# A change to a kernel

A Trainium2 kernel in Tile. Each change is traced through the code before it is run; then its result is given, and at the end why.

## The inputs

From the reference program:

~~~python
D_MODEL = 1024
BATCH = 1
SEQ = 256
DEPTH = 2
N_HEADS = 8
HEAD_DIM = 64
ATTN_WIDTH = N_HEADS * HEAD_DIM
CONV_WIDTH = 512
CONV_K = 31
DILATED_GROUPS = ((128, 1), (512, 4), (2048, 16))
BLK = 128
ROPE_THETA = 10000.0
N_EXPERT_GROUPS = 4
EXPERTS_PER_GROUP = 8
N_EXPERTS = N_EXPERT_GROUPS * EXPERTS_PER_GROUP
EXPERT_FF = 512
TOP_K_IN_GROUP = 2
MOE_BLOCK = 128
PLE_DIM = 256
EPS = 1e-6
NEG_INF = -1e30
W_IN_SPLITS = (ATTN_WIDTH, 2 * ATTN_WIDTH, 3 * ATTN_WIDTH,
               3 * ATTN_WIDTH + CONV_WIDTH, 3 * ATTN_WIDTH + 2 * CONV_WIDTH,
               3 * ATTN_WIDTH + 2 * CONV_WIDTH + D_MODEL)
W_IN_COLS = 3 * ATTN_WIDTH + 2 * CONV_WIDTH + 2 * D_MODEL
DEPTH_2 = 1
D_RNN = 1344
LRU_BLOCKS = 4
LRU_BLOCK_W = D_RNN // LRU_BLOCKS
CONV_W = 4
LRU_C = 8.0
N_HEADS_2 = 16
N_KV_GROUPS = 4
HEADS_PER_GROUP = N_HEADS_2 // N_KV_GROUPS
CMP_BLOCK = 32
CMP_STRIDE = 16
SEL_BLOCK = 64
N_SELECT = 16
WINDOW = 512
PHI_HIDDEN = 256
Q_BLOCK = 32
SEL_FORCED = 1e4
def setup_inputs(seed=0):
    out = dict(first_inputs(seed))
    for name, value in second_inputs(seed + 1).items():
        if name != "x":
            out[name + "_2"] = value
    return out
def setup_inputs(seed=0):
    import zlib
    import numpy as np
    out = dict(_drawn_inputs(seed))
    spreads = {}
    factors = {'b_route_group': 2.852,
     'gate_a_b_2': 8.0,
     'gate_x_b_2': 4.384,
     'phi_k_pe_2': 8.0,
     'phi_v_pe_2': 3.797,
     'q_norm_2': 8.0,
     'kc_norm_2': 8.0,
     'ks_norm_2': 8.0,
     'kw_norm_2': 8.0}
    for name, (base, spread) in spreads.items():
        noise = np.random.default_rng([zlib.crc32(name.encode()), seed]).standard_normal(out[name].shape)
        drawn = base * np.exp(spread * noise) if base else spread * noise
        out[name] = __import__('jax').numpy.asarray(drawn.astype(out[name].dtype))
    for name, factor in factors.items():
        out[name] = (out[name] * factor).astype(out[name].dtype)
    return out
~~~

## The kernel

This version passes the check below. Parts that the changes do not touch are left out, as marked.

~~~python
import math
from contextlib import ExitStack
import numpy as np
import concourse.bass as bass
import concourse.tile as tile
from concourse import mybir
from concourse._compat import with_exitstack
F32 = mybir.dt.float32
F32R = mybir.dt.float32r
I32 = mybir.dt.int32
U32 = mybir.dt.uint32
AF = mybir.ActivationFunctionType
ALU = mybir.AluOpType
AX = mybir.AxisListType
PSUM = bass.MemoryType.PSUM
DRAM = bass.MemoryType.DRAM
P = 128
T = 256
D = 1024
KD = D // P
# ... lines 21 to 25 left out
NE = 32
EF = 512
CAP = 32
NQ = NE // 4
# ... lines 30 to 32 left out
D_RNN = 1344
NX = 11
NH2 = 16
NG = 4
NC_ = 15
BIG = 1e30
MR_BUFS = 15
WP, WQ = 4, 3
NACC = 4
RING0, RING1 = 15, 20
SPLIT, SPLIT1 = "DP", "PD"
KR = 2
NG1 = 2
NY = 1
# ... lines 47 to 53 stand in the diff
C_COLS = 1408 + 64
FLEN = 512
def _consts():
    c = np.zeros((P, C_COLS), np.float32)
    c[:, C_ID:C_ID + P] = np.eye(P)
    c[:, C_J:C_J + P] = np.eye(P)[::-1]
    inv = np.power(np.float32(10000.0), -np.arange(0, HD, 2, dtype=np.float32) / np.float32(HD)).astype(np.float32)
    ang = np.arange(T, dtype=np.float32)[None, :] * inv[:, None]
    c[:, C_COS:C_COS + T] = np.tile(np.cos(ang), (4, 1))
    c[:, C_SIN:C_SIN + T] = np.tile(np.sin(ang), (4, 1))
    def lnmult(q, k):
        d = q[:, None] - k[None, :]
        cnt = (d <= 128) * 1 + ((d % 4 == 0) & (d <= 512)) + ((d % 16 == 0) & (d <= 2048))
        cnt = np.where(d >= 0, cnt, 0)
        return np.where(cnt > 0, 8.0 * np.log(np.maximum(cnt, 1)), -8.0 * BIG)
    c[:, C_MASK:C_MASK + P] = lnmult(np.arange(P), np.arange(P))
    c[:, C_MASK + P:C_MASK + 3 * P] = lnmult(P + np.arange(P), np.arange(T))
    i = np.arange(P)
    c[:, C_TRI:C_TRI + P] = (i[:, None] < i[None, :])
    c[:, C_ONE:C_ONE + P] = 1.0
    c[:, C_IOTA:C_IOTA + 64] = np.arange(64)[None, :]
    return c
def _buckets():
    c = np.zeros((33, FLEN), np.float32)
    dist = 255 - np.arange(FLEN)
    dd = np.maximum(dist, 0)
    df = np.maximum(dd.astype(np.float32), np.float32(1.0))
    large = 16 + (np.log(df / np.float32(16)) / np.float32(math.log(8.0)) * np.float32(16)).astype(np.int32)
    large = np.minimum(large, 31)
    b = np.where(dd < 16, dd, large)
    b = np.where(dist < 0, 32, b)
    c[b, np.arange(FLEN)] = 1.0
    return c
VEC, RV, NV = {}, {}, {}
BIGW = ["x", "p", "w_in", "w_attn_out", "w_conv_out", "w_out", "w_route_group", "w_route_expert", "b_route_group",
        "b_route_expert", "w_exp_gate", "w_exp_up", "w_exp_down", "w_ple_proj", "w_ple_gate", "norm_final",
        "w_in_2", "gate_a_w_2", "gate_x_w_2", "phi_k_w1_2", "phi_k_w2_2", "phi_v_w1_2", "phi_v_w2_2", "rel_bias_2",
        "proj_a_2", "proj_b_2", "w_out_2", "w_mlp_in_2", "w_mlp_out_2"]
def host_arrays(inp):
    out = {k: inp[k] for k in BIGW}
    out["consts"] = _consts()
    out["buck"] = _buckets()
    def cols(reg, items, p):
        got, n = [], 0
        for key, v in items:
            m = np.ascontiguousarray(v).reshape(-1, p).T
            reg[key] = n
            n += m.shape[1]
            got.append(m)
        return np.ascontiguousarray(np.concatenate(got, 1))
    it = []
# ... lines 105 to 110 stand in the diff
    it.append((("norm_mlp_2", 0), inp["norm_mlp_2"][0]))
    out["vec"] = cols(VEC, it, P)
    out["rv"] = cols(RV, [(nm, inp[nm][0]) for nm in ("gate_a_b_2", "gate_x_b_2", "lru_lambda_2")], RW)
    it = [(nm, np.concatenate([inp[nm][0]] * 2)) for nm in ("q_norm_2", "ks_norm_2", "kw_norm_2", "kc_norm_2")]
    it += [(nm, inp[nm][0]) for nm in ("phi_k_pe_2", "phi_v_pe_2")]
    it += [(nm, np.pad(inp[nm][0].reshape(-1, D_RNN), ((0, 0), (0, NX * P - D_RNN)))) for nm in ("conv_w_2", "conv_b_2")]
    out["nv"] = cols(NV, it, P)
    return out
class Kern:
    def __init__(self, ctx, tc, a, out):
        self.tc, self.nc, self.a, self.out, self.ctx = tc, tc.nc, a, out, ctx
        self.uid = 0
        self.nlo = 0
        self.split_by = SPLIT
        ec = ctx.enter_context
        self.cp = ec(tc.tile_pool(name="cp", bufs=1))
        self.wp = ec(tc.tile_pool(name="wp", bufs=WP))
        self.wq = ec(tc.tile_pool(name="wq", bufs=WQ))
        self.sm = ec(tc.tile_pool(name="sm", bufs=2))
        self.acc = ec(tc.tile_pool(name="acc", bufs=NACC, space=PSUM))
        self.aux = ec(tc.tile_pool(name="aux", bufs=8 - NACC, space=PSUM))
        self.hp = ec(tc.tile_pool(name="hp", bufs=3))
        self.loads, self.gates = [], ()
        self.dr = ec(tc.tile_pool(name="dr", bufs=1, space=DRAM))
    def n(self, s="t"):
        self.uid += 1
        return f"{s}_{self.uid}"
    def ps(self, pool=None):
        return (pool or self.acc).tile([P, 512], F32, tag="ps", name=self.n("ps"))
    def h8(self, dt=F32):
        return self.hp.tile([P, 2 * D], dt, tag="h8", name=self.n("h8"))
    def new_hT(self, get=None):
        self.hT = [(get or self.h8)(F32R).rearrange("p (k t) -> p k t", k=KD) for _ in range(2)]
    def new_hn(self):
        self.hn = self.h8().rearrange("p (t d) -> p t d", t=2)
    def slot(self, dt=F32):
        return self.mr.tile([P, 2 * D], dt, tag="mw", name=self.n("mw"))
    def held(self, dt=F32):
        t = self.slot(dt)
        self.nc.gpsimd.memset(t[:, 0:1].bitcast(F32), 0.0)
        return t
    def mm(self, out, lhsT, rhs, start, stop):
        return self.nc.tensor.matmul(out, lhsT, rhs, start=start, stop=stop)
# ... lines 154 to 158 left out
    def split(self, hi, lo, src):
        self.nc.scalar.copy(hi, src)
        self.nc.vector.tensor_tensor(lo, src, hi.bitcast(F32), op=ALU.subtract)
    def wload(self, src, kp, nk, ncol, perm=None, p0=0):
        nc = self.nc
        raw = self.wp.tile([P, 1024], F32, tag="raw", name=self.n("raw"))
        ps = slice(p0, p0 + kp)
        v = raw[ps, :nk * ncol].rearrange("p (k n) -> p k n", k=nk)
        if isinstance(src, list):
            h = kp // len(src)
            for i, sr in enumerate(src):
                nc.sync.dma_start(v[i * h:(i + 1) * h], sr)
        elif isinstance(src, tuple):
            w = ncol // len(src)
            for i, sr in enumerate(src):
                nc.sync.dma_start(v[:, :, i * w:(i + 1) * w], sr)
        else:
# ... lines 176 to 182 stand in the diff
            hv, lv = hi[ps, :nk * ncol], lo[ps, :nk * ncol]
            nc.scalar.copy(hv, raw[ps, :nk * ncol])
            self.sub(lv, raw[ps, :nk * ncol], hv)
        else:
            f = lambda t: t[:, :nk * ncol].rearrange("p (k s h j) -> p k s h j", k=nk, s=2, h=4)
            g = v.rearrange("p k (h s j) -> p k s h j", h=4, s=2)
            for s in range(2):
                nc.scalar.copy(f(hi)[:, :, s], g[:, :, s])
                self.sub(f(lo)[:, :, s], g[:, :, s], f(hi)[:, :, s])
        r = "p (k n) -> p k n"
        return (hi[ps, :nk * ncol].rearrange(r, k=nk), lo[ps, :nk * ncol].rearrange(r, k=nk))
    def wsrc(self, w, c0, ncol, kp, r0, nk):
        return w[r0:r0 + kp * nk, c0:c0 + ncol].rearrange("(k p) n -> p k n", p=kp)
    def ws(self, w, c0, ncol, M, act, sink, kp=P, nkp=4, perm=None, nk=None, src=None, tail=0):
        nk = nk or w.shape[0] // kp
        nc_ = ncol // M
        ps = self.ps()
        pv = ps[:M, :nc_ * T].rearrange("p (c t) -> p c t", c=nc_)
        parts = [(k0, min(nkp, nk - k0)) for k0 in range(0, nk, nkp)] + [(nk, 1)] * (tail > 0)
        for k0, n_k in parts:
            if k0 == nk:
                wv = self.wload(self.wsrc(w, c0, ncol, tail, nk * kp, 1), tail, 1, ncol, p0=P - tail)
            elif src is None:
                wv = self.wload(self.wsrc(w, c0, ncol, kp, k0 * kp, n_k), kp, n_k, ncol, perm)
            else:
                wv = self.wload(src(k0, n_k), kp, n_k, ncol, perm)
            last = k0 == parts[-1][0]
            for c in range(nc_):
                for n, (i, j) in enumerate(((0, 0), (0, 1), (1, 0))):
                    for k in range(n_k):
                        kk = k0 + k
                        self.mm(pv[:, c], wv[i][:, k, c * M:(c + 1) * M], act(j, kk), c == 0 and kk == 0 and n == 0,
                                last and c == nc_ - 1 and k == n_k - 1 and n == 2)
        sink(c0 // ncol, pv)
    def as_(self, w, c0, ncol, act, sink, nkp=2):
        nk = w.shape[0] // P
        pss = [self.ps() for _ in range(2)]
        for k0 in range(0, nk, nkp):
            wv = self.wload(self.wsrc(w, c0, ncol, P, k0 * P, nkp), P, nkp, ncol)
            for tt in range(2):
                for k in range(nkp):
                    kk = k0 + k
                    for n, (j, i) in enumerate(((0, 0), (0, 1), (1, 0))):
                        self.mm(pss[tt][:, :ncol], act(j, kk)[:, tt * P:(tt + 1) * P], wv[i][:, k, :],
                                kk == 0 and n == 0, kk == nk - 1 and n == 2)
        for tt in range(2):
# ... lines 229 to 234 left out
    def sq_part(self, i, src, c0, cw, tag="ss", vector=False):
# ... lines 236 to 238 left out
        for tt in range(2):
            junk = self.sm.tile([P, 512], F32, tag="junk", bufs=1, name=self.n("junk"))
            xs, acc = src[:, tt, c0:c0 + cw], self.ss[:, i, tt:tt + 1]
            if vector:
                nc.vector.tensor_tensor_reduce(out=junk[:, :cw], in0=xs, in1=xs, scale=1.0, scalar=0.0, op0=ALU.mult, op1=ALU.add, accum_out=acc)
            else:
                nc.scalar.activation(junk[:, :cw], xs, AF.Square, accum_out=acc)
    def ssq(self, n):
# ... lines 247 to 250 left out
        self.rstd(r, self.ss[:, 0], 1.0 / D, 2)
        return r
    def row(self, r):
        nc = self.nc
        dg = self.sm.tile([P, 512], F32, tag="junk", bufs=1, name=self.n("dg"))
        ps = self.ps(self.aux)
        for tt in range(2):
            nc.vector.tensor_scalar_mul(dg[:, tt * P:(tt + 1) * P], self.ident, r[:, tt:tt + 1])
            self.mm(ps[:, tt * P:(tt + 1) * P], self.ones, dg[:, tt * P:(tt + 1) * P], True, True)
        return ps
    def row_sb(self, r):
        rb = self.sm.tile([P, T], F32, tag="rB", bufs=1, name=self.n("rB"))
        self.nc.scalar.copy(rb, self.row(r)[:, :T])
# ... lines 264 to 271 stand in the diff
            ps = self.ps(self.aux)
            if plus is not None:
                parts = [(j, tt) for j in range(2) for tt in range(2)]
                for n in range(2):
                    for j, tt in parts:
                        w = plus[:, tt, j * P:(j + 1) * P] if n else src[:, tt, kds[j] * P:(kds[j] + 1) * P]
                        self.mm(ps[:, j * T + tt * P:j * T + (tt + 1) * P], w, self.ident, n == 0 and j + tt == 0, n == 1 and j + tt == 2)
            for j, kd in enumerate(kds if plus is None else ()):
                for tt in range(2):
                    self.turned = nc.tensor.transpose(ps[:, j * T + tt * P:j * T + (tt + 1) * P], src[:, tt, kd * P:(kd + 1) * P], self.ident)
            for j, kd in enumerate(kds):
                pj, g = ps[:, j * T:(j + 1) * T], self.vec[:, gcol + kd:gcol + kd + 1]
                if dst is not None:
                    if j == 0:
                        nc.vector.tensor_scalar_mul(dst[:, kd, :], pj, g)
                    else:
                        nc.scalar.activation(dst[:, kd, :], pj, AF.Copy, scale=g)
                else:
                    nc.scalar.activation(self.hT[0][:, kd, :], pj, AF.Copy, scale=g)
                    nc.vector.scalar_tensor_tensor(self.hT[1][:, kd, :], pj, g, self.hT[0][:, kd, :].bitcast(F32),
                                                   op0=ALU.mult, op1=ALU.subtract)
    def setup(self):
        nc, a, cp = self.nc, self.a, self.cp
        self.x = cp.tile([P, 2, D], F32, name="x")
        xs = a["x"][0].rearrange("(t p) d -> p t d", p=P)
        for i in range(4):
            nc.sync.dma_start(self.x[:, :, i * 256:(i + 1) * 256], xs[:, :, i * 256:(i + 1) * 256])
# ... lines 299 to 303 left out
        self.ident = cst[:, C_ID:C_ID + P]
# ... lines 305 to 320 left out
        g = VEC["norm_mix_2", 0]
        gf = VEC["norm_final", 0]
        nc.vector.tensor_tensor(self.vec[:, g:g + KD], self.vec[:, g:g + KD], self.vec[:, gf:gf + KD], op=ALU.mult)
        for l in range(DEPTH):
            w0 = VEC["w_dw", l]
            nc.vector.tensor_scalar_mul(self.vec[:, w0:w0 + 4 * CK], self.vec[:, w0:w0 + 4 * CK], 0.5)
            g0 = VEC["ln_conv_g", l]
            nc.vector.tensor_scalar_mul(self.vec[:, g0:g0 + 8], self.vec[:, g0:g0 + 8], 0.5)
    def layer(self, l):
# ... lines 330 to 334 left out
        if l == 0:
            self.new_hT()
            self.turn(self.x, VEC["norm_mix", l])
# ... lines 338 to 342 left out
        self.loads, self.ahead, self.gates = [], [], AHEAD
        with tc.tile_pool(name=f"d1_{l}", bufs=1) as dp:
            self.split_by = SPLIT1
            s8 = self.slot
# ... lines 347 to 356 left out
            w0, bd = VEC["w_dw", l], VEC["b_dw", l]
            def sink_cg(c, ps):
# ... lines 359 to 361 left out
                nc.scalar.activation(th, th, AF.Tanh, scale=0.5)
# ... lines 363 to 366 left out
            for i in range(2):
                self.ws(w_in, 2048 + 256 * i, 256, P, act, sink_cg)
                if l == 0 and i == 1:
                    with tc.issue_after(self.loads[5].ins):
# ... lines 371 to 373 left out
                self.ws(w_in, 1536 + 256 * i, 256, P, act, sink_cu)
# ... lines 375 to 381 left out
            def norm_silu():
                pm = self.ps(self.aux)
                for c in range(4):
                    self.mm(pm[:, :T], self.ones512, cacc[:, c, :], c == 0, c == 3)
# ... lines 386 to 388 left out
                pcol = self.ps(self.aux)
                for tt in range(2):
                    for c in range(4):
                        self.mm(pcol[:, tt:tt + 1], thc[:, c, tt * P:(tt + 1) * P], self.ones[:, 0:1], c == 0, c == 3)
# ... lines 393 to 395 left out
                g0 = VEC["ln_conv_g", l]
                b0 = VEC["ln_conv_b", l]
# ... lines 398 to 413 left out
            for grp in range(2):
                for nm, base in (("q", 0), ("k", 512)):
                    def sink_r(c, ps, key=(nm, grp)):
# ... lines 417 to 424 left out
                    self.ws(w_in, base + 256 * grp, 256, P, act, sink_r, perm=True)
            self.as_(w_in, 1024, 512, act, lambda tt, ps: nc.scalar.activation(v[:, tt, :], ps, AF.Copy, scale=r[:, tt:tt + 1]))
# ... lines 427 to 433 left out
            nm_ = dp.tile([P, NH, 2], F32, name="nm")
            den = dp.tile([P, NH, 2], F32, name="den")
            rows = ((0, 0, P), (1, P, T))
            for hp in range(NH // 2):
                if hp == 3:
                    cv = norm_silu()
                hs = (2 * hp, 2 * hp + 1)
                g = hp // 2
                q1, q2 = qk["q", g]
                k1, k2 = qk["k", g]
                pss = [self.ps(self.aux) for _ in hs]
                for tt, o, n in rows:
                    for i, (qq, kk) in enumerate(((q1, k1), (q2, k2))):
                        for j, h in enumerate(hs):
                            r = 32 * (h % 4)
                            self.mm(pss[j][:, o:o + n], qq[r:r + 32, tt * P:(tt + 1) * P], kk[r:r + 32, :n], i == 0, i == 1)
                ss = []
                for j, h in enumerate(hs):
                    s = part((2 * hp + j) % 4)
                    for tt, o, n in rows:
                        nc.vector.tensor_tensor_reduce(out=s[:, o:o + n], in0=pss[j][:, o:o + n], in1=self.mask[:, o:o + n], scale=-0.125,
                                                       scalar=3e38, op0=ALU.add, op1=ALU.min, accum_out=nm_[:, h, tt:tt + 1])
                    for tt, o, n in rows:
                        nc.scalar.activation(s[:, o:o + n], s[:, o:o + n], AF.Exp, bias=nm_[:, h, tt:tt + 1], scale=-1.0,
                                             accum_out=den[:, h, tt:tt + 1])
                    ss.append(s)
# ... lines 460 to 462 left out
                for j, h in enumerate(hs):
                    s = ss[j]
                    for tt, o, n in rows:
                        nc.scalar.activation(s[:, o:o + n], s[:, o:o + n], AF.Copy, scale=den[:, h, tt:tt + 1])
                    pt = self.ps(self.aux)
                    for b in range(3):
                        nc.tensor.transpose(pt[:, b * P:(b + 1) * P], s[:, b * P:(b + 1) * P], self.ident)
                    pT = dB[:, 1024 + 512 * j:1024 + 512 * j + 3 * P]
                    nc.scalar.copy(pT, pt[:, :3 * P])
                    pTs.append(pT)
                po = self.ps(self.aux)
                for j, h in enumerate(hs):
                    self.mm(po[64 * j:64 * j + 64, 0:T], v[:, 0, h * HD:(h + 1) * HD], pTs[j][:, 0:T], True, False)
                for j, h in enumerate(hs):
                    self.mm(po[64 * j:64 * j + 64, P:T], v[:, 1, h * HD:(h + 1) * HD], pTs[j][:, T:T + P], False, True)
                self.split(oT[0][:, hp, :], oT[1][:, hp, :], po[:, :T])
            def sink_g(c, ps):
                c -= 10
                dst = tha if c < 4 else thb
                d = dst[:, 2 * (c % 4):2 * (c % 4) + 2, :]
                nc.vector.tensor_tensor(d, ps, rB2, op=ALU.mult)
                nc.scalar.activation(d, d, AF.Tanh, scale=0.5)
            for i in range(8):
                self.ws(w_in, 2560 + 256 * i, 256, P, act, sink_g)
# ... lines 487 to 491 left out
            bo = VEC["b_conv_out", l]
# ... lines 493 to 500 left out
            for i in range(4):
                self.ws(a["w_attn_out"][l], 256 * i, 256, P, lambda j, k: oT[j][:, k, :], sink_a)
            for i in range(4):
                self.ws(a["w_conv_out"][l], 256 * i, 256, P, lambda j, k: cv[j][:, k, :], sink_b)
            for i in range(4):
                cs = slice(i * 256, (i + 1) * 256)
                def sink_o(tt, ps, cs=cs):
                    xs = self.x[:, tt, cs]
                    nc.vector.scalar_tensor_tensor(xs, ps, 0.5, xs, op0=ALU.mult, op1=ALU.add)
                self.as_(a["w_out"][l], i * 256, 256, lambda j, k: mg[j][:, k, :], sink_o, 4)
                if i == 0:
                    self.xT = self.h8().rearrange("p (k t) -> p k t", k=KD)
                self.turn(self.x, VEC["norm_ffn", l], dst=self.xT, kps=(i,))
                self.sq_part(i, self.x, i * 256, 256)
    def route(self, l, mp):
        nc, a = self.nc, self.a
        wr = mp.tile([P, KD, 36], F32, name="wr")
# ... lines 518 to 520 left out
        bg, be = a["b_route_group"], a["b_route_expert"]
# ... lines 522 to 531 left out
        gE, e2 = E2[:, :, :, 0], E2[:, :, :, 1]
        posm = mp.tile([P, 2, NE], F32, name="posm")
# ... lines 534 to 538 left out
        pls = [self.ps(self.aux) for _ in range(2)]
        def logits(ks):
            for k in ks:
                for tt in range(2):
                    self.mm(pls[tt][:, :36], self.xT[:, k, tt * P:(tt + 1) * P], wr[:, k, :], k == 0, k == KD - 1)
        logits(range(KR))
        with self.tc.issue_after(self.turned.ins):
            logits(range(KR, KD))
        for tt in range(2):
# ... lines 548 to 550 left out
        self.xq = self.h8()
        for tt in range(2):
# ... lines 553 to 558 left out
        for tt in range(2):
# ... lines 560 to 563 left out
        nc.vector.tensor_tensor(A, gE, e2, op=ALU.add)
        ps = self.ps(self.aux)
        self.mm(ps[:, 0:2 * NE], self.tri, A.rearrange("p t e -> p (t e)"), True, False)
        self.mm(ps[:, NE:2 * NE], self.ones, A[:, 0, :], False, True)
        nc.vector.scalar_tensor_tensor(posm.rearrange("p t e -> p (t e)"), ps[:, 0:64], 1.0, A.rearrange("p t e -> p (t e)"),
                                       op0=ALU.add, op1=ALU.mult)
        pc = self.ps(self.aux)
        for tt in range(2):
            self.mm(pc[:, :NE], self.ones, A[:, tt, :], tt == 0, tt == 1)
        def gates():
# ... lines 574 to 582 left out
            nc.vector.tensor_tensor(gE, gE, sc[:, :, 5:6].to_broadcast([P, 2, NE]), op=ALU.mult)
            nc.vector.tensor_tensor(e2, e2, sc[:, :, 6:7].to_broadcast([P, 2, NE]), op=ALU.mult)
            nc.vector.tensor_tensor(gE, gE, e2, op=ALU.add)
            cnt = mp.tile([P, NE], F32, name="cnt")
            nc.vector.tensor_copy(cnt, pc[:, :NE])
            nc.gpsimd.tensor_copy(posr, posm)
            rmax = mp.tile([P, 8], F32, name="rmax")
            cm = sc[:, 0, 7:8]
            nc.vector.max(out=rmax, in_=cnt)
            nc.vector.tensor_scalar(cnt[:, 0:7], iot[:, 1:8], float(CAP), rmax[:, 0:1], op0=ALU.mult, op1=ALU.is_lt)
            nc.vector.tensor_reduce(cm[:, 0:1], cnt[:, 0:7], axis=AX.X, op=ALU.add)
            ri = mp.tile([P, 1], I32, name="ri")
            nc.vector.tensor_copy(ri, cm[:, 0:1])
            return ri
# ... lines 597 to 636 stand in the diff
                                self.iota1.unsqueeze(1).unsqueeze(1).to_broadcast([P, 2, 4, CAP]), op=ALU.is_equal)
        sel2 = sel.rearrange("p t e c -> p t (e c)")
        self.selw = selw
        xg = self.xq[:, :1024].rearrange("p (k s) -> p k s", k=KD)
        G, U = self.ps(), self.ps()
        def gather(ks):
            ps = self.ps(self.aux)
            for j, k in enumerate(ks):
                for tt in range(2):
                    self.mm(ps[:, j * P:(j + 1) * P], self.hn[:, tt, k * P:(k + 1) * P], sel2[:, tt, :], tt == 0, tt == 1)
            k, n = ks[0], len(ks)
            nc.vector.tensor_tensor(xg[:, k:k + n, :], ps[:, :n * P].rearrange("p (k s) -> p k s", k=n),
# ... lines 649 to 668 stand in the diff
        if hook is not None:
            hook()
        nc.vector.tensor_tensor(sel, sel, gE[:, :, es].unsqueeze(3).to_broadcast([P, 2, 4, CAP]), op=ALU.mult)
# ... lines 672 to 720 stand in the diff
        with tc.tile_pool(name=f"m1_{l}", bufs=1) as mp:
            posm, posr, gE, gates = self.route(l, mp)
            pp = self.slot().rearrange("p (t d) -> p t d", t=2)
            pss = []
            wg = a["w_ple_gate"][l]
            end = l == DEPTH - 1
            wvs = {}
            def ple_k(kks, after=None):
                last = None
                for hf in range(2):
                    kp = kks[0] // 2
                    if (kp, hf) not in wvs:
                        wvs[kp, hf] = self.wload(self.wsrc(wg, hf * 512, 512, P, kp * 2 * P, 2), P, 2, 512)
                    wv = wvs[kp, hf]
                    with tc.issue_after(last.ins) if after and last else ExitStack():
                        for tt in range(2):
                            for kk in kks:
                                for n, (j, i) in enumerate(((0, 0), (0, 1), (1, 0))):
                                    last = self.mm(pss[hf][tt], self.hT[j][:, kk, tt * P:(tt + 1) * P], wv[i][:, kk % 2, :],
                                                   kk == 0 and n == 0, kk == KD - 1 and n == 2)
                    if after is not None:
                        after(hf, last)
            got = []
            def first():
                with tc.issue_after(self.selw.ins):
                    got.append(gates())
            def second():
                pin = self.slot()[:, :2 * PLE].rearrange("p (t d) -> p t d", t=2)
                nc.gpsimd.dma_start(pin, a["p"][l, 0].rearrange("(t p) d -> p t d", p=P))
                pts = self.slot(F32R)
                pT = [pts[:, 512 * i:512 * i + 512].rearrange("p (k t) -> p k t", k=2) for i in range(2)]
                ps = self.ps(self.aux)
                for k in range(2):
                    for tt in range(2):
                        nc.tensor.transpose(ps[:, k * T + tt * P:k * T + (tt + 1) * P], pin[:, tt, k * P:(k + 1) * P], self.ident)
                self.split(pts[:, 0:512], pts[:, 512:1024], ps)
                for hf in range(2):
                    self.as_(a["w_ple_proj"][l], hf * 512, 512, lambda j, k: pT[j][:, k, :],
                             lambda tt, ps, hf=hf: nc.scalar.activation(pp[:, tt, hf * 512:(hf + 1) * 512], ps, AF.Copy, scale=0.5))
                if l == 0:
                    self.block2_const()
            for q in range(NQ - NL):
                self.quad(l, q, posm, gE, hook=(first, second)[q] if q < 2 else None)
                if q == 3:
                    nx = nc.values_load(got[0][0:1, 0:1], min_val=0, max_val=7, skip_runtime_bounds_check_because="a sum of seven comparisons")
                    with tc.If(nx > 0), tc.For_i(0, nx, 1):
# ... lines 767 to 777 stand in the diff
                self.turn(self.x, VEC["norm_ple", l], kds=kds)
                c0 += cw
                if c0 % 256 == 0:
                    self.sq_part(c0 // 256 - 1, self.x, c0 - 256, 256)
                if c0 < D:
                    ple_k(kds)
            r = self.ssq(4)
            rh = self.sm.tile([P, 2], F32, tag="rh2", name=self.n("rh2"))
            nc.vector.tensor_scalar_mul(rh, r, 0.5)
            if end:
                self.gf = self.slot()[:, :D]
                ap = a["norm_final"]
                nc.sync.dma_start(self.gf, bass.AP(tensor=ap.tensor, offset=ap.offset, ap=[[0, P], [1, D]]))
                self.yf = self.slot().rearrange("p (t d) -> p t d", t=2)
            def after(hf, last):
                if hf == 0:
                    nxt.append(self.hT)
                    self.new_hT()
                    thr.append(self.slot())
                    nxt.append(self.hT)
                for c in range(2):
# ... lines 799 to 801 left out
                    for tt in range(2):
                        th = ths[:, tt]
                        nc.scalar.activation(th, pss[hf][tt][:, c * 256:(c + 1) * 256], AF.Tanh, scale=rh[:, tt:tt + 1])
                        nc.vector.scalar_tensor_tensor(th, th, 1.0, pp[:, tt, cs], op0=ALU.add, op1=ALU.mult)
                    self.hT = nxt[1]
                    with tc.issue_after(last.ins):
                        self.turn(self.x, VEC["norm_mix_2", 0] if end else VEC["norm_mix", l + 1], kds=(4 * hf + 2 * c, 4 * hf + 2 * c + 1), plus=ths)
# ... lines 809 to 812 left out
            for hf in range(2):
                for c in range(2):
                    n = 512 * (2 * hf + c)
                    xs = self.x[:, :, n // 2:n // 2 + 256]
                    nc.vector.tensor_tensor(xs, xs, thr[0][:, n:n + 512].rearrange("p (t d) -> p t d", t=2), op=ALU.add)
                    if end:
                        nc.vector.tensor_tensor(self.yf[:, :, n // 2:n // 2 + 256], xs, self.gf[:, n // 2:n // 2 + 256].unsqueeze(1).to_broadcast([P, 2, 256]), op=ALU.mult)
# ... lines 820 to 825 left out
    def final_norm(self, ssx, ssy):
# ... lines 827 to 833 left out
        self.rstd(r[:, 4:6], r[:, 2:4], 1.0 / D, 2)
# ... lines 835 to 839 left out
        nc.scalar.activation(self.x[:, 1, :], self.yf[:, 1, :], AF.Copy, scale=r1[:, 1:2])
    def block1(self):
        nc, tc = self.nc, self.tc
        with tc.tile_pool(name="mr", bufs=MR_BUFS) as mr:
            self.mr = mr
# ... lines 845 to 847 left out
    def block2_const(self):
# ... lines 849 to 859 left out
        nc.scalar.activation(z, z, AF.Exp, scale=-1.0)
# ... lines 861 to 872 left out
        tb = self.wp.tile([P, 1024], F32, tag="raw", name=self.n("raw"))
# ... lines 874 to 878 left out
        ps = self.ps(self.aux)
        self.mm(ps[:NH2, :FLEN], rb, bk, True, True)
# ... lines 881 to 883 left out
    def block2(self):
# ... lines 885 to 897 left out
        cw, cb = NV["conv_w_2"], NV["conv_b_2"]
        ba, bx = (RV[k] for k in ("gate_a_b_2", "gate_x_b_2"))
        with tc.tile_pool(name="rn", bufs=1) as rp, tc.tile_pool(name="rn2", bufs=2) as r2:
# ... lines 901 to 910 left out
            sx, sh = (self.dr.tile([D_RNN, T], F32, name=nm) for nm in ("sx", "sh"))
            half = D_RNN - (NX - 1) * P
            def conv(c, n, ps):
                nc.vector.tensor_tensor(ur[:n, c, 3:], ps, rB[:n], op=ALU.mult)
                nc.vector.tensor_scalar(xc[:n, c, :], ur[:n, c, 0:T], nv[:n, cw + c:cw + c + 1], nv[:n, cb + c:cb + c + 1], op0=ALU.mult, op1=ALU.add)
                for j in range(1, 4):
                    nc.vector.scalar_tensor_tensor(xc[:n, c, :], ur[:n, c, j:j + T], nv[:n, cw + NX * j + c:cw + NX * j + c + 1], xc[:n, c, :],
# ... lines 918 to 929 left out
            for i in range(5):
                self.ws(w_in, 256 * i, 256, P, act, sink_u)
            t0 = (NX - 1) * P
            self.ws(w_in, 0, 2 * half, P, act, sink_t, nkp=8,
# ... lines 934 to 936 left out
            for i in range(NY):
                self.ws(w_in[:, D_RNN:], 256 * i, 256, P, act, sink_ug)
            nc.sync.dma_start(HK, bass.AP(tensor=self.scr.tensor, offset=self.scr.offset, ap=[[1, P], [FLEN, NH2], [1, T]]))
            for b in range(4):
# ... lines 941 to 946 left out
                for o in range(3):
# ... lines 948 to 950 left out
                    for w, ps in ((wa, pa), (wx, px)):
                        for k in range(3):
                            for n, (i, j) in enumerate(((0, 0), (0, 1), (1, 0))):
                                self.mm(ps, w[i][:, k, o * RW:(o + 1) * RW], xp[j][:, k, :], k == 0 and n == 0, k == 2 and n == 2)
                    th = r2.tile([RW, T], F32, tag="th", name=self.n("th"))
                    nc.scalar.activation(th, pa, AF.Tanh, bias=rv[:, ba + c:ba + c + 1], scale=0.5)
                    nc.vector.tensor_scalar(W2[:, c, :], th, 1.0, spc[:, 0, c:c + 1], op0=ALU.add, op1=ALU.mult)
                    nc.scalar.activation(IX[:, c, :], px, AF.Tanh, bias=rv[:, bx + c:bx + c + 1], scale=0.5)
# ... lines 959 to 961 left out
                nc.scalar.activation(Aa[:, bs, :], W2[:, bs, :], AF.Exp, scale=-1.0)
# ... lines 963 to 965 left out
            for i in range(NY, 5):
                self.ws(w_in[:, D_RNN:], 256 * i, 256, P, act, sink_ug)
            gate_out = [self.h8().rearrange("p (c t) -> p c t", c=8)]
            def sink_g(c, ps):
                dst = gate_out[c // 4]
                d = dst[:, 2 * (c % 4):2 * (c % 4) + 2, :]
                nc.vector.tensor_tensor(d, ps, rB2, op=ALU.mult)
                nc.scalar.activation(d, d, AF.Tanh, scale=0.5)
            wg = w_in[:, 5296:7344]
            for i in range(NG1):
                self.ws(wg, 256 * i, 256, P, act, sink_g)
            nc.scalar.activation(W2, W2, AF.Sqrt, scale=0.25)
# ... lines 978 to 992 left out
        with tc.tile_pool(name="ns1", bufs=1) as sp_, tc.tile_pool(name="ns2", bufs=2) as s2p, tc.tile_pool(name="ns3", bufs=4) as s3p:
# ... lines 994 to 1001 left out
            def hstd(src, nh, tt=None):
# ... lines 1003 to 1007 left out
                if tt is None:
# ... lines 1009 to 1021 left out
            for i in range(2):
                self.ws(wc, 256 * i, 256, P, act, sink_c)
# ... lines 1024 to 1033 left out
            for kv, nm in enumerate(phi):
                nc.gpsimd.dma_start(w2[:, kv], a[nm + "_w2_2"][0].rearrange("(k p) n -> p k n", p=P))
            def phi_step(jq):
                wv = []
                for nm in phi:
                    raw = self.wp.tile([P, 1024], F32, tag="raw", name=self.n("raw"))
                    wv.append(raw.rearrange("p (k n) -> p k n", k=4))
                    nc.sync.dma_start(wv[-1], a[nm + "_w1_2"][0, jq * 512:(jq + 1) * 512, :].rearrange("(k p) n -> p k n", p=P))
                for j4 in range(4):
                    j = 4 * jq + j4
                    zps = []
                    for kv, nm in enumerate(phi):
                        pe = NV[nm + "_pe_2"]
                        zp = s3p.tile([P, NG, NC_], F32, tag="zp", name=self.n("zp"))
                        nc.vector.tensor_scalar_add(zp, zc[:, kv, :, 2 * j:2 * j + 16 * (NC_ - 1) + 1:16], nv[:, pe + j:pe + j + 1])
                        zps.append(zp.rearrange("p g c -> p (g c)"))
                    for kv in range(2):
                        self.mm(php[64 * kv:64 * kv + nz, :256], zps[kv], wv[kv][:, j4, :], j == 0, j == 15)
            for i in range(2):
# ... lines 1053 to 1060 left out
                for c in range(4 * i, 4 * i + 4, 2):
                    ps = self.ps(self.aux)
# ... lines 1063 to 1066 left out
            for i in range(2):
                kn = s2p.tile([P, 2, 256], F32, tag="kn", name=self.n("kn"))
                def sink_k(tt, ps, i=i, kn=kn):
# ... lines 1070 to 1072 left out
                    nc.scalar.activation(vv[:, tt, i, :], ps[:, 256:512], AF.Copy, scale=rr[:, tt:tt + 1])
                self.as_(w_in, 4224 + 512 * i, 512, act, sink_k)
                phi_step(2 + i)
                ps = self.ps(self.aux)
                for gp in range(2):
                    for tt in range(2):
                        nc.tensor.transpose(ps[:, gp * T + tt * P:gp * T + (tt + 1) * P], kn[:, tt, gp * P:(gp + 1) * P], self.ident)
                nc.scalar.activation(kT[:, 0:2, i, :], ps.rearrange("p (g t) -> p g t", g=2), AF.Copy, scale=nv[:, 1 + i:2 + i])
            pht = self.ps(self.aux)
            for kv in range(2):
                o = 64 * kv
                nc.scalar.activation(hs_[o:o + nz, :], php[o:o + nz, :256], AF.Gelu_apprx_tanh)
                for m in range(2):
                    c0 = (2 * kv + m) * 64
                    nc.tensor.transpose(pht[:, c0:c0 + nz], hs_[o:o + nz, m * P:(m + 1) * P], self.ident[o:o + nz, o:o + nz])
                nc.vector.tensor_copy(hid[:, kv, :, :, 0:NC_],
                                      pht[:, kv * 128:kv * 128 + 128].rearrange("p (m x) -> p m x", m=2)[:, :, :nz].rearrange("p m (g c) -> p m g c", g=NG))
            pkv = self.ps(self.aux)
            for kv in range(2):
                for m in range(2):
                    self.mm(pkv[:, kv * HD:(kv + 1) * HD], hid[:, kv, m].rearrange("p g c -> p (g c)"), w2[:, kv, m, :], m == 0, m == 1)
# ... lines 1094 to 1098 left out
            ps = self.ps(self.aux)
            nc.tensor.transpose(ps[:, :P], kcn.rearrange("p s d -> p (s d)"), self.ident)
# ... lines 1101 to 1104 left out
            def sink_gn(c, ps):
                nc.vector.tensor_tensor(gt, ps[:, 0], rB[:48], op=ALU.mult)
                nc.scalar.activation(gt, gt, AF.Tanh, scale=0.5)
                nc.vector.tensor_scalar(gt, gt, 1.0, 0.5, op0=ALU.add, op1=ALU.mult)
            self.ws(w_in[:, 5248:5296], 0, 48, 48, act, sink_gn, nkp=8)
# ... lines 1110 to 1117 left out
            pc = sp_.tile([P, 2, 4, NG, 32], F32, name="pc")
# ... lines 1119 to 1156 left out
            nm = sp_.tile([P, NH2, 4], F32, name="nm2")
# ... lines 1158 to 1225 left out
            for hf in range(2):
                def sink_o(tt, ps, hf=hf):
                    xs = self.x[:, tt, hf * 512:(hf + 1) * 512]
# ... lines 1229 to 1234 left out
        with tc.tile_pool(name="ml", bufs=1) as ml, tc.tile_pool(name="ml2", bufs=2) as ml2:
# ... lines 1236 to 1283 left out
~~~

## The check

Each version is built for the chip and then run in the instruction-level simulator with its race detector on. The run must end, and the outputs must be finite and agree with the reference within bounds. A version can fail by a data race, a semaphore race, a deadlock, NaN or inf, wrong values, a read of memory that it has not written, or a refusal by the build. The simulator fills memory that was never written with NaN and refuses most reads of bytes that still belong to an earlier tile. Tile gives a tile its slot at its first write; tiles of one tag take their slots in the order in which the code first writes them, while other ready work may be reordered; a deadlock over slots is found when the kernel is built.

## Change 1, to the kernel above

~~~diff
--- before.py
+++ after.py
@@ -47,7 +47,6 @@
 RQ = lambda nc: nc.scalar
 NL = 3
 CHUNKS = (256, 256, 256, 128, 128)
-NPRE = 4
 AHEAD = (6, 8, 10, 12, 14, 16)
 TCARGS = dict(schedule_with_timeline_sim=True)
 C_ID, C_ONE, C_COS, C_SIN, C_MASK, C_TRI, C_J, C_IOTA = 0, 128, 256, 512, 768, 1152, 1280, 1408
@@ -105,6 +104,7 @@
     for l in range(inp["norm_mix"].shape[0]):
         for nm in ("norm_mix", "norm_ffn", "norm_ple", "b_conv_out", "ln_conv_g", "ln_conv_b", "b_dw"):
             it.append(((nm, l), inp[nm][l]))
+        it.append((("norm_ffn_rows", l), np.ascontiguousarray(inp["norm_ffn"][l].reshape(P, KD).T)))
         it.append((("w_dw", l), np.ascontiguousarray(inp["w_dw"][l].reshape(CK, 4, P).transpose(1, 0, 2))))
     it.append((("norm_final", 0), inp["norm_final"]))
     it.append((("norm_mix_2", 0), inp["norm_mix_2"][0]))
@@ -176,7 +176,7 @@
             self.loads.append(nc.sync.dma_start(v, src))
             if len(self.loads) in self.gates:
                 with self.tc.issue_after(self.loads[-1].ins):
-                    self.ahead.append([self.epiece(*self.first_piece(len(self.ahead)), self.mr, "mw")])
+                    self.ahead.append(self.first_piece(len(self.ahead)))
         hi = self.wq.tile([P, 1024], F32R, tag="whi", name=self.n("whi"))
         lo = self.wq.tile([P, 1024], F32R, tag="wlo", name=self.n("wlo"))
         if perm is None:
@@ -264,8 +264,9 @@
         return rb
     def scale_hn(self, r):
         nc = self.nc
-        nc.vector.tensor_scalar_mul(self.hn[:, 0, :], self.x[:, 0, :], r[:, 0:1])
-        nc.scalar.activation(self.hn[:, 1, :], self.x[:, 1, :], AF.Copy, scale=r[:, 1:2])
+        hn, x = (t.rearrange("q t (k p) -> q t p k", k=KD) if n else t.rearrange("q t (p k) -> q t p k", k=KD) for n, t in ((1, self.hn), (0, self.x)))
+        nc.vector.tensor_scalar_mul(hn[:, 0], x[:, 0], r[:, 0:1])
+        nc.scalar.activation(hn[:, 1], x[:, 1], AF.Copy, scale=r[:, 1:2])
     def turn(self, src, gcol, dst=None, kps=(0, 1, 2, 3), kds=None, plus=None):
         nc = self.nc
         for kds in [kds] if kds else [(2 * kp, 2 * kp + 1) for kp in kps]:
@@ -597,40 +598,11 @@
         return posm, posr, gE, gates
     def quad(self, l, q, posm, gE, extra=False, hook=None):
         hd = self.quad_in(l, q, posm, gE, extra, hook)
-        for c0 in (0, 512):
-            self.quad_out((hd,), c0, 512)
+        self.quad_down(hd, l, q, extra)
     def quad_in(self, l, q, posm, gE, extra=False, hook=None):
         nc, a, tc = self.nc, self.a, self.tc
-        gcol = VEC["norm_ffn", l]
+        gcol = VEC["norm_ffn_rows", l]
         es = slice(4 * q, 4 * q + 4)
-        CW = 256 if extra else 512
-        early = {}
-        def piece(nm, k, c0, cw):
-            if extra:
-                return [self.epiece(a[nm][l, es], k, c0, cw, self.wp, "raw", queue=nc.gpsimd)]
-            if (nm, k, c0) in early:
-                return early.pop((nm, k, c0))
-            i = self.npiece
-            self.npiece += 1
-            if RING0 <= i < RING1:
-                got = []
-                for h in range(2):
-                    n = 2 * (i - RING0) + h
-                    pool, tag = (self.wp, "raw") if n < WP else (self.wq, ("whi", "wlo")[(n - WP) % 2])
-                    c, w, t = self.epiece(a[nm][l, es], k, c0 + 256 * h, 256, pool, tag)
-                    got.append((256 * h, w, t))
-                return got
-            if i == RING1:
-                return [self.epiece(a[nm][l, es], k, c0, cw, self.hp, "h8")]
-            if i < len(self.ahead):
-                return self.ahead[i]
-            if cw < EF:
-                n = EF // cw
-                if k % n == 0:
-                    self.parts = self.slot()
-                o = k % n * 4 * cw
-                return [self.epiece(a[nm][l, es], k, c0, cw, None, None, self.parts[:, o:o + 4 * cw])]
-            return [self.epiece(a[nm][l, es], k, c0, cw, self.mr, "mw")]
         b = 256 * (q % 2)
         sel = self.xq[:, 1024 + b:1280 + b].rearrange("p (t e c) -> p t e c", t=2, e=4)
         selw = nc.vector.tensor_tensor(sel, posm[:, :, es].unsqueeze(3).to_broadcast([P, 2, 4, CAP]),
@@ -649,20 +621,17 @@
                                     self.vec[:, gcol + k:gcol + k + n].unsqueeze(2).to_broadcast([P, n, P]), op=ALU.mult)
         for k in range(2):
             gather((k,))
-        for k in range(KD):
+        gather((2, 3))
+        for h in range(2):
             for nm, dst in (("w_exp_gate", G), ("w_exp_up", U)):
-                for c0 in range(0, EF, CW):
-                    for s0, sw, w in piece(nm, k, c0, CW):
-                        s0 += c0
-                        for e in range(4):
-                            last = self.mm(dst[32 * e:32 * e + 32, s0:s0 + sw], xg[:, k, 32 * e:32 * e + 32], w[:, e, :],
-                                           k == 0 and s0 == 0, k == KD - 1 and s0 + sw == EF)
-            if k < 3:
-                with tc.issue_after(last.ins):
-                    gather((2 * k + 2, 2 * k + 3))
-        if not extra and q < NQ - NL:
-            for f in range(NPRE):
-                early["w_exp_down", f, 0] = piece("w_exp_down", f, 0, EF)
+                ws = [self.piece(l, q, nm, e, h, extra) for e in range(4)]
+                for k in range(4):
+                    for e in range(4):
+                        last = self.mm(dst[32 * e:32 * e + 32, :], xg[:, 4 * h + k, 32 * e:32 * e + 32], ws[e](k), h == 0 and k == 0, h == 1 and k == 3)
+                if h == 0:
+                    with tc.issue_after(last.ins):
+                        gather((4, 5) if nm == "w_exp_gate" else (6, 7))
+        self.early = [self.piece(l, q, "w_exp_down", e, 0) for e in range(4)] if not extra and q < NQ - NL else None
         if not extra:
             self.wk = self.slot()
         wk = self.wk
@@ -672,49 +641,85 @@
         pg = self.ps(self.aux)
         for tt in range(2):
             nc.tensor.transpose(pg[:, tt * P:(tt + 1) * P], sel2[:, tt, :], self.ident)
-        sg = wk[:, 0:512]
+        sg, sp = wk[:, 1024:1536], wk[:, 0:512]
         nc.scalar.activation(sg, G, AF.Silu)
-        nc.vector.tensor_tensor(sg, sg, U, op=ALU.mult)
+        nc.vector.tensor_tensor(sp.rearrange("s (f p) -> s p f", f=4), sg.rearrange("s (p f) -> s p f", f=4), U.rearrange("s (p f) -> s p f", f=4), op=ALU.mult)
         ph = self.ps(self.aux)
         for f in range(4):
-            nc.tensor.transpose(ph[:, f * P:(f + 1) * P], sg[:, f * P:(f + 1) * P], self.ident)
+            nc.tensor.transpose(ph[:, f * P:(f + 1) * P], sp[:, f * P:(f + 1) * P], self.ident)
         nc.scalar.copy(wk[:, 512:1024], ph)
         gT = wk[:, 0:T]
         nc.vector.tensor_copy(gT, pg[:, :T])
-        return wk, gT, piece, CW
+        return wk, gT
+    def erows(self, l, q, nm, e, r0, n):
+        return self.a[nm][l, 4 * q + e].rearrange("(p r) f -> p r f", p=P)[:, r0:r0 + n, :]
+    def piece(self, l, q, nm, e, h, extra=False):
+        nr, cols = (2, D) if nm == "w_exp_down" else (4, EF)
+        if extra:
+            return self.halves(l, q, nm, e, h, nr, cols, [(self.wp, "raw")] * 2, self.nc.gpsimd)
+        i = self.npiece
+        self.npiece += 1
+        if i < len(self.ahead):
+            return self.ahead[i]
+        if RING0 <= i < RING1:
+            ns = [2 * (i - RING0) + j for j in range(2)]
+            return self.halves(l, q, nm, e, h, nr, cols, [(self.wp, "raw") if n < WP else (self.wq, ("whi", "wlo")[(n - WP) % 2]) for n in ns], self.nc.sync)
+        return self.whole(l, q, nm, e, h, nr, cols, *((self.hp, "h8") if i == RING1 else (self.mr, "mw")))
+    def whole(self, l, q, nm, e, h, nr, cols, pool, tag):
+        t = pool.tile([P, 2 * D], F32, tag=tag, name=self.n(tag)).rearrange("p (r f) -> p r f", r=nr)
+        self.nc.sync.dma_start(t, self.erows(l, q, nm, e, h * nr, nr))
+        return lambda k: t[:, k, :]
+    def halves(self, l, q, nm, e, h, nr, cols, pools, queue):
+        ts, n = [], nr // 2
+        for j, (pool, tag) in enumerate(pools):
+            t = pool.tile([P, 1024], F32, tag=tag, name=self.n(tag)).rearrange("p (r f) -> p r f", r=n)
+            queue.dma_start(t, self.erows(l, q, nm, e, h * nr + j * n, n))
+            ts.append(t)
+        return lambda k: ts[k // n][:, k % n, :]
     def first_piece(self, i):
-        w = self.a[("w_exp_gate", "w_exp_up")[i % 2] if i < 2 * KD else "w_exp_down"][self.l, 0:4]
-        return (w, i // 2, 0, EF) if i < 2 * KD else (w, i % 4, EF * ((i - 2 * KD) // 4), EF)
-    def epiece(self, w, k, c0, cw, pool, tag, t=None, queue=None):
-        n = 1024 if tag in ("raw", "whi", "wlo") else 2 * D
-        t = pool.tile([P, n], F32, tag=tag, name=self.n(tag)) if t is None else t
-        t = t[:, :4 * cw].rearrange("p (e f) -> p e f", e=4)
-        (queue or self.nc.sync).dma_start(t, w[:, k * P:(k + 1) * P, c0:c0 + cw].rearrange("e p f -> p e f"))
-        return 0, cw, t
-    def quad_out(self, hds, d0, dw, pool=None):
-        nc = self.nc
+        h, m, e = i // 8 % 2, i // 4 % 2, i % 4
+        return self.whole(self.l, 0, ("w_exp_gate", "w_exp_up")[m], e, h, 4, EF, self.mr, "mw")
+    def quad_down(self, hd, l, q, extra):
+        wk, gT = hd
+        hTt = wk[:, 512:1024].rearrange("p (f s) -> p f s", f=4)
+        Y = [self.ps() for _ in range(2)]
+        for h in range(2):
+            ws = self.early if h == 0 and self.early else [self.piece(l, q, "w_exp_down", e, h, extra) for e in range(4)]
+            for k in range(2):
+                for c in range(2):
+                    for e in range(4):
+                        self.mm(Y[c][32 * e:32 * e + 32, :], hTt[:, 2 * h + k, 32 * e:32 * e + 32], ws[e](k)[:, c * 512:(c + 1) * 512],
+                                h == 0 and k == 0, h == 1 and k == 1)
+        for c in range(2):
+            y = wk[:, 1024 + 512 * c:1536 + 512 * c]
+            self.nc.scalar.copy(y, Y[c])
+            self.scatter([(gT, y)], c * 512, 512)
+    def scatter(self, parts, d0, dw):
+        for tt in range(2):
+            pc = self.ps(self.aux)
+            for i, (gT, y) in enumerate(parts):
+                self.mm(pc[:, :dw], gT[:, tt * P:(tt + 1) * P], y, i == 0, i == len(parts) - 1)
+            xs = self.x[:, tt, d0:d0 + dw]
+            self.nc.vector.tensor_tensor(xs, xs, pc[:, :dw], op=ALU.add)
+    def quads_out(self, hds, l, d0, dw, pool=None):
         self.ny += 1
         y0 = 1024 + 512 * (self.ny % 2)
-        ys = []
-        for i, (wk, gT, piece, CW) in enumerate(hds):
+        parts = []
+        n = EF // dw
+        for q, (wk, gT) in hds:
             hTt = wk[:, 512:1024].rearrange("p (f s) -> p f s", f=4)
             Y = self.ps(pool)
-            cw = min(CW, dw)
             for f in range(4):
-                for c0 in range(0, dw, cw):
-                    for s0, sw, w in piece("w_exp_down", f, d0 + c0, cw):
-                        s0 += c0
-                        for e in range(4):
-                            self.mm(Y[32 * e:32 * e + 32, s0:s0 + sw], hTt[:, f, 32 * e:32 * e + 32], w[:, e, :],
-                                    f == 0 and s0 == 0, f == 3 and s0 + sw == dw)
-            ys.append(wk[:, y0:y0 + dw])
-            nc.scalar.copy(ys[i], Y[:, :dw])
-        for tt in range(2):
-            pc = self.ps(self.aux)
-            for i, hd in enumerate(hds):
-                self.mm(pc[:, :dw], hd[1][:, tt * P:(tt + 1) * P], ys[i], i == 0, i == len(hds) - 1)
-            xs = self.x[:, tt, d0:d0 + dw]
-            nc.vector.tensor_tensor(xs, xs, pc[:, :dw], op=ALU.add)
+                if f % n == 0:
+                    slot = self.slot()
+                w = slot[:, f % n * 4 * dw:(f % n + 1) * 4 * dw].rearrange("p (e c) -> p e c", e=4)
+                self.nc.sync.dma_start(w, self.a["w_exp_down"][l, 4 * q:4 * q + 4].rearrange("e (p f) d -> p f e d", f=4)[:, f, :, d0:d0 + dw])
+                for e in range(4):
+                    self.mm(Y[32 * e:32 * e + 32, :dw], hTt[:, f, 32 * e:32 * e + 32], w[:, e, :], f == 0, f == 3)
+            y = wk[:, y0:y0 + dw]
+            self.nc.scalar.copy(y, Y[:, :dw])
+            parts.append((gT, y))
+        self.scatter(parts, d0, dw)
     def moe_ple(self, l):
         nc, tc, a = self.nc, self.tc, self.a
         self.npiece, self.gates, self.ny = 0, (), 0
@@ -767,11 +772,11 @@
                         nc.vector.tensor_scalar_add(posr, posr, -float(CAP))
                         for q_ in range(NQ):
                             self.quad(l, q_, posr, gE, extra=True)
-            hds = [self.quad_in(l, q, posm, gE) for q in range(NQ - NL, NQ)]
+            hds = [(q, self.quad_in(l, q, posm, gE)) for q in range(NQ - NL, NQ)]
             c0 = 0
             for i, cw in enumerate(CHUNKS):
                 kds = range(c0 // P, (c0 + cw) // P)
-                self.quad_out(hds, c0, cw, self.aux)
+                self.quads_out(hds, l, c0, cw, self.aux)
                 if i == 0:
                     self.new_hT(self.slot)
                     pss.extend([self.ps() for i in range(2)] for j in range(2))
~~~

### Trace

1. Hunks in order.
- `NPRE` is removed; its only printed user, in `quad_in`, goes too.
- `host_arrays` adds 8 `vec` columns, `norm_ffn_rows`, per layer.
- `wload` prefetches through the new `first_piece` (pool `mr`, tag "mw").
- `scale_hn` writes `hn` with permuted columns.
- `quad` calls `quad_down`; `quad_in` reads the new gain and loses `piece`.
- Gate/up matmuls run per half `h`, one piece per expert; gathers move; `self.early` holds four down pieces.
- Silu moves to `wk[:, 1024:1536]`; the product goes permuted into `wk[:, 0:512]`.
- New `erows`, `piece`, `whole`, `halves`, `quad_down`, `scatter`, `quads_out` (tags "mw", "raw", "whi", "wlo", "h8", "ps").
- `moe_ple` passes `(q, hd)` pairs.

2. Does the model-dimension permutation agree on both matmul operands? In `scale_hn`, `hn` takes `"q t (k p) -> q t p k"` and `x` takes `"q t (p k) -> q t p k"`, so hn[k·128+p] = x[8p+k]·r. `gather` uses `self.hn[:, tt, k * P:(k + 1) * P]` as lhsT, so `xg[p, k]` holds feature 8p+k. `erows` with `"(p r) f -> p r f"` on 1024 rows gives r = 8; `whole` takes rows `h * 4` onward, so `ws[e](k)` at partition p is row 8p+4h+k, against `xg[:, 4 * h + k]`. Samples: h=0, k=0, p=1 is row 8 on both; h=1, k=3, p=127 is row 1023 on both. Other readers of `hn` would lie in left-out lines.

3. Gain: `reshape(P, KD).T` is M[k,p] = g[8p+k]; `cols` does `reshape(-1, p).T`, so column k, partition p is g[8p+k], the feature of step 2. The host writes it. The slices scaled in `setup` (`w0 + 4 * CK`, `g0 + 8`) still cover `w_dw` and the adjacent `ln_conv_g`, `ln_conv_b`. The allocation of `self.vec` is in left-out lines.

4. Hidden dimension: sp[f·128+p] = sg[4p+f]·U[4p+f]. Transpose f gives `hTt[p, f]` = hidden 4p+f. Down weights have 512 rows, r = 4, nr = 2: `ws[e](k)` is row 4p+2h+k against `hTt[:, 2 * h + k]`. `quads_out` uses `"e (p f) d -> p f e d"`, row 4p+f. `halves` with n = 1 gives row 2h+j under `ts[k // 1]`; with n = 2, rows 4h+2j+(k%2). All indices agree.

5. Are all `xg` blocks written before use? h=0 reads blocks 0–3, written by `gather((0,))`, `((1,))`, `((2, 3))`. Blocks 4,5 follow gate h=0 and 6,7 follow up h=0; h=1 reads 4–7 after both. Each gather group is `tt == 0` then `tt == 1` on one column block before the next start, so no open group loses its bits.

6. PSUM flags. The Trainium skill, PSUM — Partial Sum Buffer, states that a starting matmul clears written-bits over the bank on the quadrants it writes, and warns that two open groups in one bank and quadrant cannot both start. G and U: expert e owns quadrant e, one start at `h == 0 and k == 0`, all 512 columns. `Y[0]` and `Y[1]` are separate live tiles, one start per quadrant each. All four experts read operands from partition 0, so these are column tiles of one row tile. Pool `acc` has 4 slots: G, U, Y[0], Y[1]; G and U are released by the Silu and the product, which precede Y in dataflow. `pss` claims `acc` only inside `ple_k`, after all `quad_in` calls.

7. Regions of `wk`. `sg` 1024:1536 is written by Silu, read by the product, then overwritten by y for c=0; c=1 uses 1536:2048. `sp` 0:512 is fully written, read by four transposes, then `gT` overwrites 0:256. These are accesses of one tile, ordered by Tile. The product has one PSUM input (U) and one SBUF input, legal on VectorE; Silu reads PSUM on ScalarE. In `quads_out`, dw=256 gives n=2, two f per slot, 2·1024 = 2048 columns; dw=128 gives n=4, 4·512 = 2048.

8. Piece numbering. `first_piece(i)` decodes e = i%4, m = i//4%2, h = i//8; `quad_in` requests h, then nm, then e. `AHEAD` yields 6 pieces: gate h0 e0–3, up h0 e0–1, matching i = 0–5. Quad 0 takes i = 0–15 gate/up, 16–19 early, 20–23 down h=1. Ring range 15–19: n = 0..9 maps to raw ×4 (i=15,16), then whi, wlo alternating (i=17,18,19), three each. That equals `WP, WQ = 4, 3` exactly, so all ten fit at once. i=20 takes "h8" from a pool of 3; printed holders there are `hn` and `xq`, with `xT` released after `logits`, leaving a slot.

9. Can the "mw" ring of 15 stall for ever? The new loops need four pieces live together, since e is innermost. Quad 0: pieces 0–14 are 15 tiles, as many as the ring has slots; group 12–14 needs none of 0–3 released, whose matmuls need nothing later. `wk` follows. Middle quad: holders are the previous `wk`, current `wk`, `pp`, `pin`, `pts`, four early pieces, four h=1 pieces: 13 at most, plus any holders in left-out lines. The early pieces are written before `wk` but wait only on gate/up slots, freed by matmuls independent of `wk`. Last three quads: three `wk`, `pp`, two `hT`, one or two weight slots. `self.early` is reset to None there and for `extra`. No cycle forms.

10. The `extra` path: four experts × two halves = 8 "raw" tiles per group, pool size 4. Gate, h=0: write order is e0a, e0b, e1a, e1b, then e2a. e2a needs a free slot. e0a is read at k=0,1 and e0b at k=2,3, for e=0 only. Code order of matmuls is k0e0, k0e1, k0e2; if TensorE held that order, k0e2 would wait on e2a, which waits on k1e0, a cycle. Is the order binding? k1e0 depends on k0e0 (partitions 0–31 of G), e0a and `xg`; k0e2 writes partitions 64–95, disjoint bytes. Ready work may be reordered, so k1e0 could run ahead, free e0a, and let e2a load. Against that, all these matmuls write one bank of one tile, and Tile keeps bank-level dependencies, giving two TensorE instructions in one bank queue order. That edge puts k0e2 before k1e0. Then e0a and e1a wait on k=1, e0b and e1b on k=2,3, all behind k0e2, and no slot frees. The old code held one "raw" tile for all four experts, so this demand is new. The down loop repeats it: e0a is last read at c=1, behind c=0, e=2. The block under `tc.If(nx > 0)` is scheduled at build whatever `nx` is, and as a discrete unit, so nothing outside frees a slot.

11. Remaining: the `erows` DMAs have contiguous rows, fp32 to fp32, partition from dim 0; no new semaphores; `vec` grows by 64 bytes per partition.

12. Weighing. Layouts, flags and first writes close. The one fault is step 10: eight "raw" tiles per group over four slots, in an order that bank-level ordering fixes. It would be met at build, before any simulation, on every input. The doubt is whether the scheduler may run experts 0 and 1 ahead on their disjoint quadrants; if so the version should pass. The forecast is a slot deadlock found at build.

Verdict before the run: it deadlocks (chance of passing: 30 in 100).

### Result

The version deadlocked.

~~~text
DeadlockException: Deadlock detected!
Tile raw_454_3271 (needed by I-3272, InstDMACopy from kernel.py::676) is waiting for a slot of tag 'raw' of pool 'wp' (bufs=4); all of that tag's slots are held by raw_450_3263, raw_451_3265, raw_452_3267, raw_453_3269.
If the tiles on a line above must be live at the same time, raise bufs= for their tag or give some of them another tag.
  line 1285, in kernel: with tile.TileContext(nc, **TCARGS) as tc:
~~~

## Trying a fix

Step 10 found this: raw_450 to raw_453 are the halves of experts 0 and 1, and raw_454 opens expert 2. A repair must finish each expert before the next needs slots; putting `e` outermost does so, likewise in `quad_down`, without raising `bufs=4`.

~~~diff
--- before.py
+++ after.py
@@ -626,6 +626,6 @@
             for nm, dst in (("w_exp_gate", G), ("w_exp_up", U)):
                 ws = [self.piece(l, q, nm, e, h, extra) for e in range(4)]
-                for k in range(4):
-                    for e in range(4):
+                for e in range(4):
+                    for k in range(4):
                         last = self.mm(dst[32 * e:32 * e + 32, :], xg[:, 4 * h + k, 32 * e:32 * e + 32], ws[e](k), h == 0 and k == 0, h == 1 and k == 3)
                 if h == 0:
@@ -686,7 +686,7 @@
         for h in range(2):
             ws = self.early if h == 0 and self.early else [self.piece(l, q, "w_exp_down", e, h, extra) for e in range(4)]
-            for k in range(2):
-                for c in range(2):
-                    for e in range(4):
+            for e in range(4):
+                for k in range(2):
+                    for c in range(2):
                         self.mm(Y[c][32 * e:32 * e + 32, :], hTt[:, 2 * h + k, 32 * e:32 * e + 32], ws[e](k)[:, c * 512:(c + 1) * 512],
                                 h == 0 and k == 0, h == 1 and k == 1)
~~~

Expert 0 needs only its own two tiles, so its matmuls free slots for expert 2, and experts 1 and 3 follow alike. Each expert keeps its own quadrant, one start and the same order of sums, so values stay. No tile or byte is added. The remaining risk is a second fault that the build stop hid, such as a slot cycle in "mw" through left-out holders, or a left-out reader of the permuted `hn`. A pass is likelier. Chance of passing: 82 in 100.

The patched version passed the check.

The pass confirms that `e` outermost builds and gives right values in simulation; the patched version was not run on a chip. It cures the fault, but changes the non-`extra` order too, giving up consecutive matmuls on four quadrants. The `quad_down` hunk was not tested alone. "must finish each expert before the next needs slots" is too strong: four slots hold experts 0 and 1 together, so in the first group only experts 2 and 3 wait for a slot.

## Why change 1 failed

The rule that decides the case is slot count against last reads in the written order: a tile gives up its slot only after its last read, so when all slots of the tag are held and every last read that could free one is ordered (here likely by bank-level ordering within one tile) behind a matmul that needs the waiting tile, a cycle closes. It comes from the code and the build's message, and the patch that passed, which changes only the order of the loops, bears it out. Before the change, one tile per piece covered all four experts in the `extra` path.

On a chip. The build stops while the instructions are being ordered, so no program exists and nothing reaches a chip.

The trace in hindsight. Step 10 decided the case: its count of eight tiles over four slots holds. One sentence of step 10 does not follow from its own argument: "The down loop repeats it". There the matmul k=0, c=1, e=0 writes `Y[1]`, another tile and so another bank than `Y[0]`, so bank order does not put it behind k=0, c=0, e=2, and expert 0's first half could be freed. The doubt of step 12 is settled in effect: the scheduler did not free a slot by running experts 0 and 1 ahead. The message names neither bank-level ordering as the mechanism nor the loop that the tiles belong to, so the ordering stays likely, and that the gate loop stalled first is read from the code. `quad_down` also asks for eight tiles per group; whether it would deadlock by itself is not shown, since the patched version reorders both loops. Steps 2, 3, 8 and 9 rested partly on left-out lines (readers of `hn`, size of `vec`, holders of "h8" and "mw"); the patched version keeps those layouts and pools, and its pass supports them in the simulator only.

To carry over. When a change splits a tile or reorders the loops that read it, count the tiles of each tag that must be live together in the written order of the reads and compare with `bufs`. Do this for every path, including blocks under `tc.If` that draw on a smaller pool.
